# Per-head norm, centring, variance and bonus sums as 64×64 PE blocks issued in concurrent pairs, with their PSUM banks and consumers rearranged

A Trainium2 kernel in raw Bass, reviewed for correctness before it was run.

## The reference

~~~python
import jax, jax.numpy as jnp
from jax import lax
import numpy as np
D_MODEL = 1024
BATCH = 1
SEQ = 2048
DEPTH = 1
CHUNK = 64
CONV_WIDTH = 3
D_CONV = D_MODEL
HEAD_DIM = 64
N_HEADS = D_MODEL // HEAD_DIM
D_RWKV = N_HEADS * HEAD_DIM
DECAY_RANK = 64
AAA_RANK = 64
VMIX_RANK = 32
GATE_RANK = 128
N_EXPERTS = 32
N_GROUPS = 8
EXPERTS_PER_GROUP = N_EXPERTS // N_GROUPS
TOP_K = 2
D_EXPERT = 512
M_BLK = 128
NORM_EPS = 1e-6
LN_X_EPS = 64e-5
N_PLAIN = 3 * D_CONV + 2 * D_MODEL
N_SHIFT = 3 * D_RWKV + DECAY_RANK + AAA_RANK + GATE_RANK
N_IN = N_PLAIN + N_SHIFT
kernel_name = 'hybrid_conv_rwkv7_grouped_moe_trunk'
def rms_norm(x, gain):
    x32 = x.astype(jnp.float32)
    y = x32 * lax.rsqrt(jnp.mean(x32 * x32, axis=-1, keepdims=True) + NORM_EPS)
    return (y * gain.astype(jnp.float32)).astype(x.dtype)
def token_shift(p):
    return jnp.pad(p, ((0, 0), (1, 0), (0, 0)))[:, :-1]
def causal_dwconv(u, w):
    s = u.shape[1]
    up = jnp.pad(u, ((0, 0), (CONV_WIDTH - 1, 0), (0, 0)))
    return sum(up[:, j:j + s] * w[j] for j in range(CONV_WIDTH))
def wkv7(r, decay, k, v, kk, a):
    bn, s = r.shape[0], r.shape[1]
    nc = s // CHUNK
    def to_chunks(t):
        return t.reshape(bn, nc, CHUNK, N_HEADS, HEAD_DIM).transpose(1, 2, 0, 3, 4)
    xs = (to_chunks(r), to_chunks(decay), to_chunks(k), to_chunks(v), to_chunks(kk), to_chunks(a))
    def step(state, inp):
        r_t, w_t, k_t, v_t, kk_t, a_t = inp
        sa = jnp.einsum('bhvk,bhk->bhv', state, kk_t)
        state = (state * w_t[:, :, None, :]
                 - sa[..., None] * (kk_t * a_t)[:, :, None, :]
                 + v_t[..., None] * k_t[:, :, None, :])
        y = jnp.einsum('bhvk,bhk->bhv', state, r_t)
        return state, y
    def chunk_step(state, chunk_inp):
        return lax.scan(step, state, chunk_inp)
    s0 = jnp.zeros((bn, N_HEADS, HEAD_DIM, HEAD_DIM), jnp.float32)
    _, y = lax.scan(chunk_step, s0, xs)
    return y.transpose(2, 0, 1, 3, 4).reshape(bn, s, N_HEADS, HEAD_DIM)
def heads(t):
    return t.reshape(t.shape[0], t.shape[1], N_HEADS, HEAD_DIM)
def token_mixer(h, v_first, w_in, token_mu, conv_w, w0, decay_up, a0, aaa_up, gate_up,
                k_k, k_a, r_k, ln_x_w, ln_x_b, vmix, w_out):
    bn, s, _ = h.shape
    p = h @ w_in
    plain, rw = p[..., :N_PLAIN], p[..., N_PLAIN:]
    rw = rw + (token_shift(rw) - rw) * token_mu
    cb, cc, ch, ga, gb = jnp.split(plain, [D_CONV, 2 * D_CONV, 3 * D_CONV, 3 * D_CONV + D_MODEL], axis=-1)
    y_conv = cb * causal_dwconv(cc * ch, conv_w)
    r, k, v, wd, ad, gd = jnp.split(
        rw, [D_RWKV, 2 * D_RWKV, 3 * D_RWKV, 3 * D_RWKV + DECAY_RANK, 3 * D_RWKV + DECAY_RANK + AAA_RANK], axis=-1)
    w_log = -jax.nn.softplus(-(w0 + jnp.tanh(wd) @ decay_up).astype(jnp.float32)) - 0.5
    decay = jnp.exp(-jnp.exp(w_log))
    a = jax.nn.sigmoid(a0 + ad @ aaa_up)
    g = jax.nn.sigmoid(gd) @ gate_up
    if vmix is None:
        v_first = v
    else:
        vmix_down, vmix_up, v0 = vmix
        v = v + (v_first - v) * jax.nn.sigmoid(v0 + (h @ vmix_down) @ vmix_up)
    kk = heads(k * k_k).astype(jnp.float32)
    kk = kk / jnp.maximum(jnp.sqrt(jnp.sum(kk * kk, axis=-1, keepdims=True)), 1e-12)
    k = k * (1.0 + (a - 1.0) * k_a)
    r_h = heads(r).astype(jnp.float32)
    k_h = heads(k).astype(jnp.float32)
    v_h = heads(v).astype(jnp.float32)
    a_h = heads(a).astype(jnp.float32)
    y = wkv7(r_h, heads(decay), k_h, v_h, kk, a_h)
    mu = jnp.mean(y, axis=-1, keepdims=True)
    var = jnp.mean(jnp.square(y - mu), axis=-1, keepdims=True)
    yn = ((y - mu) * lax.rsqrt(var + LN_X_EPS)).reshape(bn, s, D_RWKV)
    yn = yn * ln_x_w.astype(jnp.float32) + ln_x_b.astype(jnp.float32)
    bonus = jnp.sum(r_h * k_h * r_k.astype(jnp.float32), axis=-1, keepdims=True) * v_h
    y_rwkv = ((yn + bonus.reshape(bn, s, D_RWKV)) * g.astype(jnp.float32)).astype(h.dtype)
    merged = jax.nn.sigmoid(ga) * y_conv + jax.nn.sigmoid(gb) * y_rwkv
    return merged @ w_out, v_first
def moe(h, w_router, router_bias, w_e_in, w_e_out):
    bn, s, d = h.shape
    hf = h.reshape(bn * s, d)
    t = hf.shape[0]
    n_assign = t * TOP_K
    aff = jax.nn.sigmoid((hf @ w_router).astype(jnp.float32))
    sel = (aff + router_bias.astype(jnp.float32)).reshape(t, N_GROUPS, EXPERTS_PER_GROUP)
    gscore = jnp.sum(lax.top_k(sel, TOP_K)[0], axis=-1)
    gsel = jnp.argmax(gscore, axis=-1).astype(jnp.int32)
    cand = jnp.take_along_axis(sel, gsel[:, None, None], axis=1)[:, 0]
    _, local = lax.top_k(cand, TOP_K)
    eidx = gsel[:, None] * EXPERTS_PER_GROUP + local
    wts = jnp.take_along_axis(aff, eidx, axis=-1)
    wts = wts / jnp.sum(wts, axis=-1, keepdims=True)
    flat_e = eidx.reshape(n_assign)
    order = jnp.argsort(flat_e)
    sorted_e = flat_e[order]
    tok = order // TOP_K
    sizes = jnp.bincount(flat_e, length=N_EXPERTS)
    padded = (sizes + M_BLK - 1) // M_BLK * M_BLK
    pad_end = jnp.cumsum(padded)
    pad_start = pad_end - padded
    start = jnp.cumsum(sizes) - sizes
    dest = pad_start[sorted_e] + jnp.arange(n_assign) - start[sorted_e]
    n_rows = n_assign + N_EXPERTS * M_BLK
    n_blocks = n_rows // M_BLK
    buf = jnp.zeros((n_rows, d), h.dtype).at[dest].set(hf[tok])
    blk_e = jnp.minimum(jnp.searchsorted(pad_end, jnp.arange(n_blocks) * M_BLK, side='right'), N_EXPERTS - 1)
    def expert_block(args):
        xb, e = args
        gate, up = jnp.split(xb @ w_e_in[e], 2, axis=-1)
        return (jax.nn.silu(gate) * up) @ w_e_out[e]
    yb = lax.map(expert_block, (buf.reshape(n_blocks, M_BLK, d), blk_e))
    ye = yb.reshape(n_rows, d)[dest] * wts.reshape(n_assign)[order][:, None].astype(h.dtype)
    return jnp.zeros_like(hf).at[tok].add(ye).reshape(bn, s, d)
def setup_inputs(seed: int = 0) -> dict:
    key = jax.random.key(seed)
    ks = jax.random.split(key, 32)
    f32 = jnp.float32
    nrm = lambda k, shape, scale: jax.random.normal(k, shape, f32) * scale
    inv = lambda n: float(n) ** -0.5
    return {
        'x': nrm(ks[0], (BATCH, SEQ, D_MODEL), 1.0),
        'c': nrm(ks[1], (BATCH, D_MODEL), 1.0),
        'w_ada': nrm(ks[2], (DEPTH, D_MODEL, 6 * D_MODEL), 0.5 * inv(D_MODEL)),
        'b_ada': nrm(ks[3], (DEPTH, 6 * D_MODEL), 0.01),
        'norm1_gain': 1.0 + nrm(ks[4], (DEPTH, D_MODEL), 0.05),
        'norm2_gain': 1.0 + nrm(ks[5], (DEPTH, D_MODEL), 0.05),
        'w_in': nrm(ks[6], (DEPTH, D_MODEL, N_IN), inv(D_MODEL)),
        'token_mu': jax.random.uniform(ks[7], (DEPTH, N_SHIFT), f32),
        'conv_w': nrm(ks[8], (DEPTH, CONV_WIDTH, D_CONV), inv(CONV_WIDTH)),
        'w0': jnp.linspace(-6.0, -1.0, D_RWKV, dtype=f32)[None, :] + nrm(ks[9], (DEPTH, D_RWKV), 0.1),
        'decay_up': nrm(ks[10], (DEPTH, DECAY_RANK, D_RWKV), 0.1 * inv(DECAY_RANK)),
        'a0': nrm(ks[11], (DEPTH, D_RWKV), 0.1),
        'aaa_up': nrm(ks[12], (DEPTH, AAA_RANK, D_RWKV), 0.5 * inv(AAA_RANK)),
        'gate_up': nrm(ks[13], (DEPTH, GATE_RANK, D_RWKV), inv(GATE_RANK)),
        'k_k': 0.85 + nrm(ks[14], (DEPTH, D_RWKV), 0.05),
        'k_a': 1.0 + nrm(ks[15], (DEPTH, D_RWKV), 0.05),
        'r_k': nrm(ks[16], (DEPTH, N_HEADS, HEAD_DIM), 0.1),
        'ln_x_w': 1.0 + nrm(ks[17], (DEPTH, D_RWKV), 0.05),
        'ln_x_b': nrm(ks[18], (DEPTH, D_RWKV), 0.01),
        'vmix_down': nrm(ks[19], (DEPTH - 1, D_MODEL, VMIX_RANK), inv(D_MODEL)),
        'vmix_up': nrm(ks[20], (DEPTH - 1, VMIX_RANK, D_RWKV), inv(VMIX_RANK)),
        'v0': nrm(ks[21], (DEPTH - 1, D_RWKV), 0.1),
        'w_out': nrm(ks[22], (DEPTH, D_MODEL, D_MODEL), inv(D_MODEL)),
        'w_router': nrm(ks[23], (D_MODEL, N_EXPERTS), inv(D_MODEL)),
        'router_bias': nrm(ks[24], (N_EXPERTS,), 0.01),
        'w_expert_in': nrm(ks[25], (DEPTH, N_EXPERTS, D_MODEL, 2 * D_EXPERT), inv(D_MODEL)),
        'w_expert_out': nrm(ks[26], (DEPTH, N_EXPERTS, D_EXPERT, D_MODEL), inv(D_EXPERT)),
        'final_gain': 1.0 + nrm(ks[27], (D_MODEL,), 0.05),
    }
def reference(x, c, w_ada, b_ada, norm1_gain, norm2_gain, w_in, token_mu, conv_w, w0,
              decay_up, a0, aaa_up, gate_up, k_k, k_a, r_k, ln_x_w, ln_x_b,
              vmix_down, vmix_up, v0, w_out, w_router, router_bias,
              w_expert_in, w_expert_out, final_gain):
    v_first = None
    cond = jax.nn.silu(c)
    for l in range(DEPTH):
        ada = (cond @ w_ada[l] + b_ada[l])[:, None, :]
        sh1, sc1, g1, sh2, sc2, g2 = jnp.split(ada, 6, axis=-1)
        h = rms_norm(x, norm1_gain[l]) * (1.0 + sc1) + sh1
        vmix = None if l == 0 else (vmix_down[l - 1], vmix_up[l - 1], v0[l - 1])
        mix, v_first = token_mixer(h, v_first, w_in[l], token_mu[l], conv_w[l], w0[l], decay_up[l],
                                   a0[l], aaa_up[l], gate_up[l], k_k[l], k_a[l], r_k[l],
                                   ln_x_w[l], ln_x_b[l], vmix, w_out[l])
        x = x + g1 * mix
        h2 = rms_norm(x, norm2_gain[l]) * (1.0 + sc2) + sh2
        x = x + g2 * moe(h2, w_router, router_bias, w_expert_in[l], w_expert_out[l])
    return rms_norm(x, final_gain)
_drawn_inputs = setup_inputs
def setup_inputs(seed=0):
    import zlib
    import numpy as np
    out = dict(_drawn_inputs(seed))
    spreads = {}
    factors = {'decay_up': 8.0,
     'a0': 4.535,
     'k_k': 4.097,
     'k_a': 3.375,
     'ln_x_w': 3.959,
     'ln_x_b': 34.188}
    for name, (base, spread) in spreads.items():
        noise = np.random.default_rng([zlib.crc32(name.encode()), seed]).standard_normal(out[name].shape)
        drawn = base * np.exp(spread * noise) if base else spread * noise
        out[name] = __import__('jax').numpy.asarray(drawn.astype(out[name].dtype))
    for name, factor in factors.items():
        out[name] = (out[name] * factor).astype(out[name].dtype)
    return out
~~~

## The kernel before

This version passed the check below.

Parts that the change does not touch are left out, as marked.

~~~python
import math
from contextlib import ExitStack
import concourse.bass as bass
from concourse import mybir
F32 = mybir.dt.float32
I32 = mybir.dt.int32
U32 = mybir.dt.uint32
ALU = mybir.AluOpType
ACT = mybir.ActivationFunctionType
AX = mybir.AxisListType
ds = bass.ds
P = 128
D = 1024
KT = D // P
T = 2048
G = 512
NG = T // G
C = 64
NC = G // C
STEPS = KT * NG
NTILE = T // P
HD = 64
NE = 32
NGRP = 8
EPG = NE // NGRP
DE = 512
NS = T * 2 // P
NP = NE // 2
NB = NS + NP
NF = 4
NBLK = NB
RING = 8
EPS = 1e-6
LNX_EPS = 64e-5
DECAY_SCALE = -math.exp(-0.5)
TINY_SHIFT = 2.0 ** 30
N_PLAIN = 5 * D
RANK_COL = N_PLAIN + 3 * D
COLS = [("k", N_PLAIN + D), ("r", N_PLAIN), ("v", N_PLAIN + 2 * D), ("ch", 2 * D), ("cc", D), ("cb", 0),
        ("ga", 3 * D), ("gb", 4 * D)]
PAIR_COLS = [(COLS[2 * n][1], COLS[2 * n + 1][1]) for n in range(4)]
NPROD = 7
KH = KT // 2
GH = G // 2
(U_T2, U_B11, U_T1, U_T3, U_B21, U_B22, U_T4) = range(NPROD)
(W_S2, W_A11, W_S1, W_S3, W_A12, W_S4, W_A22) = range(NPROD)
NSUM = 5
(Q_MUR, Q_MUK, Q_MUV, Q_KK, Q_KA, Q_A0, Q_W0, Q_RK, Q_LNW, Q_LNB, Q_CW0, Q_CW1, Q_CW2, Q_N1, Q_OMR, Q_OMK,
 Q_OMV, Q_OKA) = range(18)
NLOAD = 14
NQ = 18
# ... lines 52 to 63 left out
SCHED = sched_plan()
PLAN = [(name, lv, b, 0) for what, name, *more in SCHED if what == "use" and 1 in more[1]
        for lv in more[:1] for b in range(2)]
NUSE = len(PLAN)
# ... lines 68 to 72 left out
ON_ACT = [u for u in PLAN if on_act(u)]
ON_DVE = [u for u in PLAN if not on_act(u)]
def build(nc, io, out):
    ctx = ExitStack()
    with ctx:
# ... lines 78 to 89 left out
        S = {n: ctx.enter_context(nc.semaphore(n)) for n in names}
        by_slot = "ada_w x_in mT_in x5_in xn2_out xg_in y_out".split()
        SL = {n: [ctx.enter_context(nc.semaphore(f"{n}{s}")) for s in range(2)] for n in by_slot}
        o_out, O_BASE = SL["mT_in"] + SL["xn2_out"], 16 * NTILE // 2
        y8_in = SL["xg_in"] + [ctx.enter_context(nc.semaphore(f"y8_in{s}")) for s in range(2)]
# ... lines 95 to 97 left out
        X_USES = NTILE // 2
        w_in_sem = [ctx.enter_context(nc.semaphore(f"w_pair{n}_in")) for n in range(4)]
        h_in_sem = [ctx.enter_context(nc.semaphore(f"h_{n}_in")) for n in range(NPROD)]
        ring_sem, RING_BASE = h_in_sem + w_in_sem[0:1], 16 * STEPS
        def sb(stack, name, shape, dt=F32):
            return stack.enter_context(nc.sbuf_tensor(name, shape, dt))
        def dram(name, shape, dt=F32):
            return nc.dram_tensor(name, shape, dt, kind="Internal").ap()
# ... lines 106 to 112 left out
        banks = [ctx.enter_context(nc.psum_tensor(f"bank{i}", [P, 512], F32)) for i in range(4)]
        DUO = [ctx.enter_context(nc.psum_tensor(f"duo{i}", [P, 2, 512], F32)) for i in range(2)]
        PJ = banks[0:2]
        M0, M1 = banks[2], banks[3]
        SA, SB, SC, SD = DUO[0][:, 1, :], DUO[1][:, 0, :], DUO[1][:, 1, :], DUO[0][:, 0, :]
        banks += [SA, SB, SC, SD]
        PAIRS = [(SD, SA), (SB, SC)]
        TB = [PJ[0], PJ[1], SA, SB]
        TRIO = [(SA, SD, PJ[1]), (SB, PJ[0], SC)]
# ... lines 122 to 130 left out
        PT = sb(ctx, "PT", [P, NQ, KT + 1])
# ... lines 132 to 141 left out
        UP = sb(main, "UP", [P, 3, P])
# ... lines 143 to 183 left out
        AR = [sb(p4, f"AR{x}", [P, NC, 2 * HD]) for x in range(2)]
# ... lines 185 to 230 left out
        IDX = sb(ctx, "IDX", [P, NB], U32)
        blk = sb(ctx, "blk", [1, NS + 2 * NP], I32)
        pc = ExitStack()
        RW = NTILE * NE
# ... lines 235 to 311 left out
        ADA_OF = [(4, 5), (6, 7), (8, 9), (10, 11)]
        EARLY = NTILE - 4
# ... lines 314 to 344 left out
        X_SLOTS = (0, 1, 4, 5)
# ... lines 346 to 352 left out
        NDV, NTK = len(ON_DVE), len(ON_ACT)
# ... lines 354 to 368 left out
        HALF = (slice(0, 64), slice(64, 128))
# ... lines 370 to 373 left out
        XB, YB = PJ, (M0, M1)
        X_LAST, Y_LAST = (SD, SA), (SB, SC)
        def prior(i):
            return None if isinstance(i, int) and i == 0 else i - 1
        def prior2(i):
            return None if isinstance(i, int) and i < 2 else i - 2
        def group(i):
# ... lines 381 to 389 left out
        PLACE = ((0, 1), (0, 0), (1, 0), (2, 0), (0, 0), (1, 0), (2, 0))
# ... lines 391 to 397 left out
        LO, HI = slice(0, GH), slice(GH, G)
        @block.sync
        def _(sp):
# ... lines 401 to 435 left out
            def load_ups(ct):
                sp.dma_start(UP[0:64, 0, :], io["decay_up"][0, :, ds(ct * P, P)]).then_inc(S["ups_in"], 16)
                sp.dma_start(UP[64:128, 1, :], io["aaa_up"][0, :, ds(ct * P, P)]).then_inc(S["ups_in"], 16)
            def load_gate(ct):
                sp.dma_start(UP[:, 2, :], io["gate_up"][0, :, ds(ct * P, P)]).then_inc(S["gate_in"], 16)
            load_ada(0)
            load_ada(1)
# ... lines 443 to 459 left out
            sp.dma_start(WAc[:, :], rank_s[0, :, 0:G]).then_inc(S["wa_in"], 16)
            sp.dma_start(GDc[:, :], rank_s[1, :, 0:G]).then_inc(S["gd_in"], 16)
            for pr in range(2):
                load_pair(pr, 0)
# ... lines 464 to 478 left out
            for pr in range(2, 4):
                load_pair(pr, 0)
            def load_step(ct, g, final=False):
                i = ct * NG + g
                nxt = (g + 1) % NG
# ... lines 484 to 503 left out
                if not final:
                    sp.wait_ge(S["gup_done"], i + 1)
                    if turn:
                        load_gate(ct + 1)
                    sp.dma_start(GDc[:, :], rank_s[1, :, nxt * G:nxt * G + G]).then_inc(S["gd_in"], 16)
            for g in range(NG):
                load_step(0, g)
# ... lines 511 to 515 left out
            sp.wait_ge(S["proj_done"], 4 * NPROD * STEPS)
            sp.wait_ge(S["gup_done"], STEPS)
            sp.dma_start(wo[:, :, :], w_out).then_inc(S["wo_in"], 16)
            sp.dma_start(wr[:, :, :], io["w_router"].rearrange("(k p) e -> p k e", p=P)).then_inc(S["wo_in"], 16)
# ... lines 520 to 564 left out
            OWNER = {}
# ... lines 566 to 626 left out
        def _(pool):
# ... lines 628 to 687 left out
            FOLDED = 16 * KT + 3
# ... lines 689 to 747 left out
        def _(pe):
# ... lines 749 to 777 left out
            def rank(g):
# ... lines 779 to 782 left out
                for m in range(2):
                    if g:
                        pe.wait_ge(S["rank_mixed"], 2 * (g - 1) + m + 1)
                    for k in range(KT):
                        ins = mm((M0, M1)[m][:, :], wrank[:, k, m * P:m * P + P], h_group(g)[:, k, :],
                                 start=k == 0, stop=k == KT - 1)
                    ins.then_inc(S["rank_done"], 1)
# ... lines 790 to 801 left out
                for n in ADA_OF[g]:
                    ada_columns(n)
            pe.wait_ge(S["ada_col"], 12)
            tr(SA[0:48, 0:P], adaT[:, :], ident[:, :]).then_inc(S["ada_T"], 1)
            def tile_no(i):
                return i // NG
            def zdec(i):
                pe.wait_ge(S["wa_in"], i * 16 + 16)
                pe.wait_ge(S["ups_in"], tile_no(i) * 32 + 32)
                if not first(i):
                    pe.wait_ge(S["tok_copied"], i * NTK)
                pe.sem_inc(S["pair_go"])
                mm(SB[:, :], UP[0:64, 0, :], WAc[0:64, :], start=True, stop=True).then_inc(S["zdec_done"], 1)
            def zaaa(i):
                mm(SC[:, :], UP[64:128, 1, :], WAc[64:128, :], start=True, stop=True).then_inc(S["zaaa_done"], 1)
            def norm(i):
                pe.wait_ge(S["ksq_ready"], i + 1)
                pe.wait_ge(S["a_ready"], i + 1)
                if prior2(i) is not None:
                    pe.wait_ge(S["yT_summed"], i - 1)
                if not first(i):
                    pe.wait_ge(S["branch"], i * 3)
                mm(M0[:, :], ones_bd[:, :], sq[:, :], start=True, stop=True).then_inc(S["norm_done"], 1)
            def gup(i):
                pe.wait_ge(S["gd_in"], i * 16 + 16)
                pe.wait_ge(S["gate_in"], tile_no(i) * 16 + 16)
                if prior2(i) is None:
                    pe.wait_ge(S["P_step"], i * 2 + 2)
                else:
                    pe.wait_ge(S["yc_step"], i * 2 - 2)
                mm(M1[:, :], UP[:, 2, :], GDc[:, :], start=True, stop=True).then_inc(S["gup_done"], 1)
            def bonus(i):
                pe.wait_ge(S["rk_ready"], i + 1)
                pe.wait_ge(S["rkbd_ready"], i + 1)
                if prior2(i) is None:
                    pe.wait_ge(S["norm_max"], i + 1)
                else:
                    pe.wait_ge(S["rs_step"], i * 2 - 3)
                mm(M0[:, :], rkbd[:, :], rk[:, :], start=True, stop=True).then_inc(S["bonus_done"], 1)
            def centred(q, bk=M1):
                pe.wait_ge(S["yT_summed"], q + 1)
                mm(bk[:, :], center[:, :], yT[:, :], start=True, stop=True).then_inc(S["center_done"], 1)
            def variance(q, bk=M0):
                pe.wait_ge(S["yc_step"], q * 2 + 2)
                mm(bk[:, :], ones_bd[:, :], sq[:, :], start=True, stop=True).then_inc(S["var_done"], 1)
            def proj(i, pr, n):
                if n == 0:
                    pe.wait_ge(S["w_step"], tile_no(i) * 16 + pr * 4 + 4)
                    if pr == 0 and not first(i):
                        pe.wait_ge(S["gram_evac"], i * NDV)
                        pe.wait_ge(S["tok_copied"], i * NTK)
                        pe.wait_ge(S["u_made"], i)
                    if pr == 1:
                        pe.wait_ge(S["sg_ready"], i + 1)
# ... lines 856 to 862 left out
                if pr == 0:
                    pe.wait_ge(h_in_sem[n], i * 16 + 16)
                    if n == 3 and prior2(i) is not None:
                        pe.wait_ge(S["S_updated"], (i - 1) * NC)
                if n == 4:
# ... lines 868 to 877 left out
            def seq_ahead(q, c, p, xb=XB):
                if c == 0:
                    if isinstance(q, int) and q == STEPS - 1:
                        pe.wait_ge(S["yT_summed"], q)
                    else:
                        pe.wait_ge(S["summed"], sum_count(q + 1, 3, NSUM - 1))
# ... lines 884 to 915 left out
            def seq_sy(q, c, p, xb=XB, yb=YB):
# ... lines 917 to 919 left out
                elif not (isinstance(q, int) and q == STEPS - 1):
                    pe.wait_ge(S["branch"], q * 3 + 6)
                pe.sem_inc(S["pair_go"])
                k, a = divmod(c, 2)
# ... lines 924 to 950 left out
            TILES = ((0, 0), (1, 1), (0, 1), (1, 0))
# ... lines 952 to 995 left out
            def product(i, p, kind, lv, turns):
                if 0 in turns:
# ... lines 998 to 1002 left out
                    for engines in (evac_at, tok_at):
                        mine = [r for r in reads if r in engines]
                        if mine:
                            wait_evac(pe, i, max(mine, key=lambda r: use_at[r]))
                    if (kind, lv) == ("Z", 1):
                        pe.wait_ge(S["T_seeded"], i + 1)
# ... lines 1009 to 1012 left out
                    if kind == "TR":
                        pe.wait_ge((S["shifted"], S["hats"], S["hats"])[lv // 2],
                                   (i * 3 + 3, i * 2 + 1, i * 2 + 2)[lv // 2])
                    pe.sem_inc(S["pair_go"])
                if kind == "TR":
                    turned(kind, lv, p)
# ... lines 1019 to 1022 left out
                else:
                    four_tiles(kind, lv, turns, p)
            def inverse_and_recurrence(i, p):
                q = prior(i)
                if q is not None:
                    seq_ahead(q, 0, 1 - p)
                pe.wait_ge(S["first_out"], i * 3 + 3)
                pe.wait_ge(S["summed"], sum_count(i, 3, NSUM - 1))
                pe.wait_ge(S["operands"], i * 5 + 4)
                for what, name, *more in SCHED:
                    if what == "use":
                        product(i, p, name, *more)
                    elif q is not None:
                        {"x": seq_x, "u": seq_u, "sy": seq_sy}[name](q, more[0], 1 - p)
            def head(i):
                q = prior2(i)
                zdec(i)
                zaaa(i)
                pair(i, 0)
                pair(i, 1, range(4))
                norm(i)
                if q is not None:
                    centred(q)
                pair(i, 1, range(4, NPROD))
            def tail(i, p):
                q = prior2(i)
                pair(i, 2, range(2))
                if q is not None:
                    variance(q)
                pair(i, 2, range(2, NPROD))
                pair(i, 3)
                bonus(i)
                gup(i)
                inverse_and_recurrence(i, p)
            pe.wait_ge(S["cleared"], 5)
            head(0)
            tail(0, 0)
            head(1)
            tail(1, 1)
            head(2)
            with pe.Fori(1, STEPS // 2 - 1) as h:
                tail(h * 2, 0)
                head(h * 2 + 1)
                tail(h * 2 + 1, 1)
                head(h * 2 + 2)
            tail(STEPS - 2, 0)
            head(STEPS - 1)
            tail(STEPS - 1, 1)
            def out_mm(n, s, j, k):
                if j == 0 and k == 0:
# ... lines 1073 to 1079 left out
            pe.wait_ge(S["S_updated"], (STEPS - 1) * NC)
            pe.wait_ge(S["yT_summed"], STEPS - 1)
            pe.wait_ge(S["wo_in"], 32)
            parts = [(0, 0, j, k) for j in range(2) for k in range(KT)] + [(1, 1, 0, k) for k in range(KT)]
            seq_ahead(STEPS - 1, 0, 1, X_LAST)
            for c in range(NC):
# ... lines 1086 to 1088 left out
                if c == 0:
                    centred(STEPS - 2, M1)
                if c == 1:
                    variance(STEPS - 2, M1)
                out_mm(*parts[3 * c + 1])
                seq_sy(STEPS - 1, c, 1, X_LAST, Y_LAST)
                out_mm(*parts[3 * c + 2])
            pe.wait_ge(S["rs_step"], STEPS * 2 - 3)
            for k in range(2):
                out_mm(1, 1, 1, k)
# ... lines 1099 to 1133 left out
            out_half(2, 0, 0)
            pe.wait_ge(S["yc_step"], STEPS * 2)
            pe.wait_ge(S["rs_step"], STEPS * 2 - 1)
            xn_T(0, 0)
            out_half(2, 0, 1)
# ... lines 1139 to 1168 left out
            mm(M0[0:1, 0:NB], bcol[:, 0:1], ident[:, 0:NB], start=True, stop=True)
            mm(M1[0:1, 0:2 * NP], bcol[:, 1:2], pcol[:, :], start=True, stop=True).then_inc(S["rank_mm"], 1)
            for j in range(2):
                pe.wait_ge(S["hot_ready"], j + 1)
# ... lines 1173 to 1178 left out
            LANE = (slice(0, 64), slice(64, 128))
# ... lines 1180 to 1254 left out
            LAST_H = NB // 6 - 1
# ... lines 1256 to 1263 left out
        def _(act):
# ... lines 1265 to 1276 left out
            def norm_x(g):
# ... lines 1278 to 1284 left out
                cols = slice(4 * g, 4 * g + 4)
                fn(xst[:, 1, cols], xst[:, 0, cols], ACT.Ln, scale=1.0 / D, bias=epsc[:, 0:1]).then_inc(S["ln_done"], 4)
                act.wait_ge(S["ln_done"], 4 * g + 4)
                fn(xst[:, 2, cols], xst[:, 1, cols], ACT.Exp, scale=-0.5).then_inc(S["rstd"], 4)
            def evac_x(g):
                if g >= 2:
# ... lines 1291 to 1293 left out
                for k in range(0, KT, 2):
                    act.wait_ge(S["tr_done"], KT * g + k + 1)
                    fn(h_group(g)[:, k, :], TB[k % 4][:, :], ACT.Identity,
                       scale=modc[:, 0, k:k + 1], bias=modc[:, 1, k:k + 1]).then_inc(S["T_act"], 1)
            def rank_scale(g, m):
                n = 2 * g + m
# ... lines 1300 to 1330 left out
            def copy_begun(q, c, xb=XB):
                act.wait_ge(S["x_begun"], q * NC + c + 1)
                hp = HALF[1 - c % 2]
                fn(xsb[hp, :], xb[c % 2][hp, 2 * HD:3 * HD], ACT.Copy, scale=-1.0).then_inc(S["x_ahead"], 1)
            def copy_x(q, c, xb=XB):
                act.wait_ge(S["x_done"], q * NC + c + 1)
                fn(xs[:, :], xb[1 - c % 2][:, 0:HD], ACT.Copy, scale=-1.0).then_inc(S["x_copied"], 1)
            def copy_u(q, c, xb=XB):
                act.wait_ge(S["u_done"], q * NC + c + 1)
                ha = HALF[c % 2]
                for h in range(2):
                    ins = fn(ut[ha, h, :], xb[h][ha, 0:HD], ACT.Copy)
                ins.then_inc(S["u_copied"], 1)
            def copy_y(q, yb=YB):
                act.wait_ge(S["y_done"], q * NC + NC)
                if not first(q):
                    act.wait_ge(S["merged_ready"], q)
                for hp, bk in zip(HALF, yb):
                    ins = fn(yT[hp, :], bk[hp, :], ACT.Copy)
                ins.then_inc(S["yT_copied"], 1)
            def centre(q, bk=M1):
                act.wait_ge(S["center_done"], q + 1)
                fn(yc[:, :], bk[:, :], ACT.Copy).then_inc(S["yc_step"], 1)
                fn(sq[:, :], bk[:, :], ACT.Square).then_inc(S["yc_step"], 1)
            def rstd(q, bk=M0):
                act.wait_ge(S["var_done"], q + 1)
                fn(rs[:, :], bk[:, :], ACT.Ln, scale=1.0 / HD, bias=epsc[:, 1:2]).then_inc(S["rs_step"], 1)
                act.wait_ge(S["rs_step"], q * 2 + 1)
                fn(rs[:, :], rs[:, :], ACT.Exp, scale=-0.5).then_inc(S["rs_step"], 1)
            def step(i, p):
                q, q2 = prior(i), prior2(i)
                par = pars[p]
                act.wait_ge(S["par_step"], i + 1)
                if not first(i):
                    act.wait_ge(S["shifted"], i * 3)
                fn(T3[:, :, 0:1], T3[:, :, G:G + 1], ACT.Copy, scale=nz[:, ds(group(i), 1)]).then_inc(S["carry_saved"], 1)
                act.wait_ge(S["carry_saved"], i + 1)
                def half(pr):
                    act.wait_ge(S["proj_done"], prod_count(i, pr, 1))
                    if pr:
                        act.wait_ge(S["summed"], sum_count(i, pr - 1, 0))
                    elif not first(i):
# ... lines 1373 to 1377 left out
                def scaled(m, t, q_mu):
                    fn(t[:, :], T3[:, m, 0:G], ACT.Copy, scale=par[:, q_mu:q_mu + 1]).then_inc(S["shift_scaled"], 1)
                act.wait_ge(S["zdec_done"], i + 1)
                fn(sg[:, :], SB[:, :], ACT.Sigmoid, bias=par[:, Q_W0:Q_W0 + 1]).then_inc(S["sg_ready"], 1)
                act.wait_ge(S["zaaa_done"], i + 1)
                if not first(i):
                    act.wait_ge(S["b_ready"], i)
                fn(at[:, :], SC[:, :], ACT.Sigmoid, bias=par[:, Q_A0:Q_A0 + 1]).then_inc(S["a_ready"], 1)
                half(0)
                first_half(0, 0)
# ... lines 1388 to 1395 left out
                scaled(1, rt, Q_MUR)
                act.wait_ge(S["shifted"], i * 3 + 1)
                if not first(i):
                    act.wait_ge(S["branch"], i * 3 - 2)
                fn(sq[:, :], kt[:, :], ACT.Square, scale=par[:, Q_KK:Q_KK + 1]).then_inc(S["ksq_ready"], 1)
                half(1)
                act.wait_ge(S["cum_done"], i + 1)
# ... lines 1403 to 1405 left out
                fn(Pb[:, :, 1:C + 1], Pinv[:, :].rearrange("p (c t) -> p c t", t=C), ACT.Exp, scale=DECAY_SCALE)\
                    .then_inc(S["P_step"], 1)
                act.wait_ge(S["P_step"], i * 2 + 1)
                fn(Pinv[:, :], Pinv[:, :], ACT.Exp, scale=-DECAY_SCALE).then_inc(S["P_step"], 1)
                first_half(1, 2)
                act.wait_ge(S["norm_max"], i + 1)
                fn(rn[:, :], rn[:, :], ACT.Ln, scale=TINY_SHIFT).then_inc(S["rn_step"], 1)
                act.wait_ge(S["rn_step"], i * 2 + 1)
                fn(rn[:, :], rn[:, :], ACT.Exp, scale=-0.5, bias=epsc[:, 2:3]).then_inc(S["rn_step"], 1)
                act.wait_ge(S["first_out"], i * 3 + 2)
                act.wait_ge(S["summed"], sum_count(i, 1, 3))
                if not first(i):
                    act.wait_ge(S["branch"], i * 3)
                    wait_gram(act, i - 1, ("TR", 1, 1, 0))
                scaled(2, vt, Q_MUV)
# ... lines 1421 to 1431 left out
                act.wait_ge(S["summed"], sum_count(i, 3, 4))
                fn(gg[p][:, :], gg[p][:, :], ACT.Sigmoid).then_inc(S["gates"], 1)
                def copy_tok(m):
                    u = ("TR", m, 1, 0)
# ... lines 1436 to 1479 left out
            def norm2(n, s):
# ... lines 1481 to 1484 left out
                act.wait_ge(S["sumsq"], NTILE + n + 1)
                fn(st5[:, s, 1:2], st5[:, s, 0:1], ACT.Ln, scale=1.0 / D, bias=epsc[:, 0:1]).then_inc(S["ln_done"], 1)
                act.wait_ge(S["ln_done"], NTILE + n + 1)
                fn(st5[:, s, 2:3], st5[:, s, 1:2], ACT.Exp, scale=-0.5).then_inc(S["rstd"], 1)
            def evac5(n, s):
                act.wait_ge(S["tr_done"], 2 * NTILE + n * 2 + 1)
# ... lines 1491 to 1567 left out
            LAST_H = NB // 6 - 1
# ... lines 1569 to 1580 left out
            def rstd8(n, s):
                pair = slice(s, s + 2)
                act.wait_ge(S["sumsq"], 2 * NTILE + n + 2)
                fn(st8[:, pair, 1], st8[:, pair, 0], ACT.Ln, scale=1.0 / D, bias=epsc[:, 0:1]).then_inc(S["ln_done"], 1)
                act.wait_ge(S["ln_done"], 2 * NTILE + n // 2 + 1)
                if not new8(n):
                    act.wait_ge(S["o_ready"], n - NF + 2)
                fn(st8[:, pair, 2], st8[:, pair, 1], ACT.Exp, scale=-0.5).then_inc(S["rstd"], 1)
            for s in range(2):
                act.wait_ge(SL["y_out"][s], 16 * ((NBLK + 1 - s) // 2))
# ... lines 1591 to 1595 left out
        def _(dve):
            V = nc.vector
# ... lines 1598 to 1661 left out
            def scale_x(g):
                dve.wait_ge(S["rstd"], 4 * g + 4)
                for t in range(4):
                    V.tensor_scalar(xt[:, g % 2, t], xt[:, g % 2, t], xst[:, 2, 4 * g + t:4 * g + t + 1], None, ALU.mult)\
# ... lines 1666 to 1743 left out
            def y_sum(q, yb=YB):
                dve.wait_ge(S["yT_copied"], q + 1)
                for h in range(2):
                    other = by_half(yT[HALF[h], :])[:, 1 - h]
                    ins = V.tensor_tensor(other, other, by_half(yb[1 - h][HALF[h], :])[:, 1 - h], ALU.add)
                ins.then_inc(S["yT_summed"], 1)
            def post(q, p, ks=range(5)):
                if 0 in ks:
                    dve.wait_ge(S["rs_step"], q * 2 + 2)
                    dve.wait_ge(S["yc_step"], q * 2 + 1)
                    V.tensor_tensor(yc[:, :], yc[:, :], rs[:, :], ALU.mult).then_inc(S["post_step"], 1)
                if 1 in ks:
                    dve.wait_ge(S["post_step"], q * 4 + 1)
                    V.tensor_scalar(yc[:, :], yc[:, :], parQ[:, Q_LNW:Q_LNW + 1], parQ[:, Q_LNB:Q_LNB + 1],
                                    ALU.mult, ALU.add).then_inc(S["post_step"], 1)
                if 2 in ks:
                    dve.wait_ge(S["post_step"], q * 4 + 2)
                    V.tensor_tensor(yc[:, :], yc[:, :], bv[p][:, :], ALU.add).then_inc(S["post_step"], 1)
                if 3 in ks:
                    dve.wait_ge(S["post_step"], q * 4 + 3)
                    V.tensor_tensor(yc[:, :], yc[:, :], gg[p][:, :], ALU.mult).then_inc(S["post_step"], 1)
                if 4 in ks:
                    dve.wait_ge(S["post_step"], q * 4 + 4)
# ... lines 1767 to 1772 left out
            def mixed(i, m, t, scalar):
                dve.wait_ge(S["shift_scaled"], i * 3 + m + 1)
                V.scalar_tensor_tensor(out=t[:, :], in0=T3[:, m, 1:G + 1], scalar=scalar,
                                       in1=t[:, :], op0=ALU.mult, op1=ALU.add).then_inc(S["shifted"], 1)
            def begin_sums(i, pr):
                dve.wait_ge(S["half_copied"], i * 4 + pr + 1)
# ... lines 1779 to 1797 left out
            def step(i, p):
                q, q2 = prior(i), prior2(i)
                par = pars[p]
                dve.wait_ge(S["par_step"], i + 1)
# ... lines 1802 to 1810 left out
                if not first(i):
                    dve.wait_ge(S["bonus_done"], i)
                V.tensor_scalar(rkbd[:, :], ones_bd[:, :], par[:, Q_RK:Q_RK + 1], None, ALU.mult)\
                    .then_inc(S["rkbd_ready"], 1)
                dve.wait_ge(S["carry_saved"], i + 1)
                second_of_y(i, 0, T3[:, 1, GH + 1:G + 1])
                second_of_x(i, 0, T3[:, 0, GH + 1:G + 1])
                first_of_y(i, 0, T3[:, 1, 1:GH + 1])
                mixed(i, 0, kt, par[:, Q_OMK:Q_OMK + 1])
                dve.wait_ge(S["km_step"], i * 2 + 1)
                dve.wait_ge(S["shifted"], i * 3 + 1)
                V.tensor_tensor(km[:, :], km[:, :], kt[:, :], ALU.mult).then_inc(S["km_step"], 1)
                mixed(i, 1, rt, par[:, Q_OMR:Q_OMR + 1])
                dve.wait_ge(S["shifted"], i * 3 + 2)
                dve.wait_ge(S["km_step"], i * 2 + 2)
                dve.wait_ge(S["cum_done"], i + 1)
                V.tensor_tensor(rk[:, :], rt[:, :], km[:, :], ALU.mult).then_inc(S["rk_ready"], 1)
                begin_sums(i, 1)
                second_of_y(i, 1, chs[:, HI])
                dve.wait_ge(S["norm_done"], i + 1)
                V.tensor_scalar(rn[:, :], M0[:, :], 1e-24, None, ALU.max).then_inc(S["norm_max"], 1)
                second_of_x(i, 1, T3[:, 2, GH + 1:G + 1])
                first_of_y(i, 1, chs[:, LO])
                dve.wait_ge(S["rn_step"], i * 2 + 2)
                V.scalar_tensor_tensor(out=kk[:, :], in0=kt[:, :], scalar=par[:, Q_KK:Q_KK + 1], in1=rn[:, :],
                                       op0=ALU.mult, op1=ALU.mult).then_inc(S["kk_ready"], 1)
                if q2 is not None:
                    dve.wait_ge(S["y_done"], i * NC - NC)
                    dve.wait_ge(S["S_updated"], i * NC - NC)
                if q is not None:
                    start_seq(q)
                dve.wait_ge(S["P_step"], i * 2 + 1)
                dve.wait_ge(S["kk_ready"], i + 1)
                def c3(t):
                    return t[:, :].rearrange("p (c t) -> p c t", t=C)
                V.tensor_tensor(AR[p][:, :, 0:HD], c3(rt), Pb[:, :, 1:C + 1], ALU.mult).then_inc(S["operands"], 1)
                V.tensor_copy(pcs[p][:, :], Pb[:, :, C:C + 1].rearrange("p c o -> p (c o)")).then_inc(S["operands"], 1)
                V.tensor_tensor(AR[p][:, :, HD:2 * HD], c3(kk), Pb[:, :, 0:C], ALU.mult).then_inc(S["operands"], 1)
                mixed(i, 2, vt, par[:, Q_OMV:Q_OMV + 1])
                begin_sums(i, 2)
                dve.wait_ge(S["operands"], i * 5 + 3)
                V.tensor_tensor(kk[:, :], kk[:, :], at[:, :], ALU.mult).then_inc(S["b_ready"], 1)
                dve.wait_ge(S["P_step"], i * 2 + 2)
                dve.wait_ge(S["b_ready"], i + 1)
                V.tensor_tensor(Bb[:, :, :], c3(kk), c3(Pinv), ALU.mult).then_inc(S["operands"], 1)
                V.tensor_tensor(Kb[:, :, :], c3(km), c3(Pinv), ALU.mult).then_inc(S["operands"], 1)
                if not first(i):
                    dve.wait_ge(S["u_made"], i)
                V.tensor_scalar(ub[:, 0:2], ub[:, G:G + 2], nz[:, ds(group(i), 1)], None, ALU.mult)\
                    .then_inc(S["u_carry"], 1)
                if q2 is not None:
                    V.tensor_copy(parQ[:, :], PT[:, :, ds(q2 // NG, 1)].rearrange("p a b -> p (a b)"))\
                        .then_inc(S["parq_step"], 1)
                second_of_y(i, 2, cbb[:, HI])
                if q2 is not None:
                    dve.wait_ge(S["parq_step"], i - 1)
                    post(q2, p)
                    dve.wait_ge(S["merged_ready"], i - 1)
                dve.wait_ge(S["u_carry"], i + 1)
                dve.wait_ge(S["summed"], sum_count(i, 1, NSUM - 1))
                dve.wait_ge(S["proj_done"], prod_count(i, 2, 4))
                V.tensor_tensor(ub[:, 2:GH + 2], place(2, 1), chs[:, LO], ALU.mult).then_inc(S["u_part"], 1)
                second_of_x(i, 2, ub[:, GH + 2:G + 2])
                dve.wait_ge(S["summed"], sum_count(i, 2, 3))
                dve.wait_ge(S["u_part"], i + 1)
                V.tensor_tensor(ub[:, GH + 2:G + 2], ub[:, GH + 2:G + 2], chs[:, HI], ALU.mult).then_inc(S["u_made"], 1)
                first_of_y(i, 2, cbb[:, LO])
                dve.wait_ge(S["u_made"], i + 1)
                V.tensor_scalar(cg[:, :], ub[:, 0:G], par[:, Q_CW0:Q_CW0 + 1], None, ALU.mult).then_inc(S["conv_step"], 1)
                dve.wait_ge(S["conv_step"], i * 3 + 1)
                V.scalar_tensor_tensor(out=cg[:, :], in0=ub[:, 1:G + 1], scalar=par[:, Q_CW1:Q_CW1 + 1],
                                       in1=cg[:, :], op0=ALU.mult, op1=ALU.add).then_inc(S["conv_step"], 1)
                begin_sums(i, 3)
                if q is not None:
                    dve.wait_ge(S["gates"], i * 2)
                next_par(i + 1, 1 - p)
                dve.wait_ge(S["conv_step"], i * 3 + 2)
                V.scalar_tensor_tensor(out=cg[:, :], in0=ub[:, 2:G + 2], scalar=par[:, Q_CW2:Q_CW2 + 1],
                                       in1=cg[:, :], op0=ALU.mult, op1=ALU.add).then_inc(S["conv_step"], 1)
                dve.wait_ge(S["conv_step"], i * 3 + 3)
                dve.wait_ge(S["summed"], sum_count(i, 2, NSUM - 1))
                V.tensor_tensor(cg[:, :], cbb[:, :], cg[:, :], ALU.mult).then_inc(S["cb_gated"], 1)
                second_of_y(i, 3, gg[p][:, HI])
                second_of_x(i, 3, chs[:, HI])
                first_of_y(i, 3, gg[p][:, LO])
                dve.wait_ge(S["cb_gated"], i + 1)
                dve.wait_ge(S["gates"], i * 2 + 1)
                dve.wait_ge(S["first_out"], i * 3 + 3)
                V.tensor_tensor(conv[p][:, :], cg[:, :], chs[:, :], ALU.mult).then_inc(S["branch"], 1)
                dve.wait_ge(S["bonus_done"], i + 1)
                V.tensor_tensor(bv[p][:, :], M0[:, :], vt[:, :], ALU.mult).then_inc(S["branch"], 1)
                dve.wait_ge(S["gates"], i * 2 + 2)
                dve.wait_ge(S["gup_done"], i + 1)
                V.tensor_tensor(gg[p][:, :], M1[:, :], gg[p][:, :], ALU.mult).then_inc(S["branch"], 1)
                def over(m, n):
                    return m.unsqueeze(1).to_broadcast([P, n, m.shape[1]])
                def T_of(h):
                    return Tm[:, :, :].rearrange("p (k h) t -> p h k t", h=2)[:, h]
                def evacuate(kind, lv, b):
                    u = (kind, lv, b, 0)
                    wait_gram(dve, i, u)
                    bk = bank(u)[:, 0:4 * HD].rearrange("p (c t) -> p c t", t=HD)
                    cs = slice(4 * b, 4 * b + 4)
                    if kind == "L":
                        ins = V.tensor_tensor(T_of(b), bk, over(m0s[:, :], 4), ALU.mult)
                    elif kind in ("LT", "GK"):
                        ins = V.tensor_tensor((LTb if kind == "LT" else GKb)[p][:, cs, :],
                                              bank(u)[:, :].rearrange("p (c t) -> p c t", t=P),
                                              over(mN[:, :], 4), ALU.mult)
                    elif kind == "T":
                        ins = V.tensor_tensor(T_of(b), T_of(b), bk, ALU.subtract)
                    elif kind == "QT":
                        ins = V.tensor_copy(Q_of(p, b), turned_in(u))
                    else:
                        ins = V.tensor_tensor(Qm[p][:, cs, :], Qm[p][:, cs, :], bk, ALU.subtract)
                    ins.then_inc(S["gram_evac"], 1)
                def evacuate_Z(lv):
# ... lines 1928 to 1933 left out
                def half_seeds():
                    dve.wait_ge(S["gram_evac"], i * NDV + evac_at["LT", 0, 1, 0] + 1)
                    for a in range(2):
                        ins = V.tensor_tensor(Qm[p][HALF[1], 4 * a:4 * a + 4, :], LTb[p][HALF[a], 4:8, HD:2 * HD],
                                              m0Ts[HALF[a], :].unsqueeze(1).to_broadcast([HD, 4, HD]), ALU.mult)
                    ins.then_inc(S["Q_half"], 1)
                def hop(name, c):
                    if q is not None and name == "sy":
                        S_update(q, c, 1 - p)
                done = None
# ... lines 1944 to 1967 left out
            for c in range(NC):
                S_update(STEPS - 1, c, 1, X_LAST)
                if c == 0:
                    dve.wait_ge(S["branch"], STEPS * 3)
                if 2 <= c < 7:
                    post(STEPS - 2, 0, [c - 2])
# ... lines 1974 to 1988 left out
            def scale5(n, s):
                dve.wait_ge(S["rstd"], NTILE + n + 1)
                if not (isinstance(n, int) and n < 2):
                    dve.wait_ge(S["tr_done"], 2 * NTILE + (n - 1) * 2)
# ... lines 1993 to 2000 left out
            TT, TS, RED = V.tensor_tensor, V.tensor_scalar, V.tensor_reduce
# ... lines 2002 to 2006 left out
            PART = [(0, EARLY), (EARLY, NTILE)]
# ... lines 2008 to 2206 left out
            def out8(n, s):
                dve.wait_ge(S["rstd"], 2 * NTILE + n // 2 + 1)
                if not new8(n):
                    dve.wait_ge(o_out[s], O_BASE + (n // NF) * 16)
# ... lines 2211 to 2220 left out
_INS = ['x', 'c', 'w_ada', 'b_ada', 'norm1_gain', 'norm2_gain', 'w_in', 'token_mu', 'conv_w', 'w0', 'decay_up', 'a0',
        'aaa_up', 'gate_up', 'k_k', 'k_a', 'r_k', 'ln_x_w', 'ln_x_b', 'w_out', 'w_router', 'router_bias',
        'w_expert_in', 'w_expert_out', 'final_gain']
def kernel(**inputs):
# ... lines 2225 to 2230 left out
    for name in _INS:
        a = _np.ascontiguousarray(inputs[name])
        arrays[f"in_{name}_dram"] = a
        io[name] = nc.dram_tensor(f"in_{name}_dram", a.shape, _mybir.dt.from_np(a.dtype), kind="ExternalInput").ap()
    out = nc.dram_tensor("out_0_dram", (1, T, D), F32, kind="ExternalOutput").ap()
# ... lines 2236 to 2239 left out
~~~

## The change

The four block-diagonal 128×128 products of each step (key norm, centring, variance, bonus) waste half the PE array on zero blocks. Each becomes two 64×64 products, and two quantities are issued back to back on four distinct array tiles: centring with norm, and variance with bonus. One of each pair is written crossed, so its readers swap halves on the way out of PSUM. The bonus moves to M1 and is consumed earlier, the gate product moves to M0, and a run of PE semaphore increments precedes the step sequence.

~~~diff
--- before.py
+++ after.py
@@ -813,32 +813,41 @@
                 pe.sem_inc(S["pair_go"])
                 mm(SB[:, :], UP[0:64, 0, :], WAc[0:64, :], start=True, stop=True).then_inc(S["zdec_done"], 1)
             def zaaa(i):
                 mm(SC[:, :], UP[64:128, 1, :], WAc[64:128, :], start=True, stop=True).then_inc(S["zaaa_done"], 1)
-            def norm(i):
+            def blocks(bk, weights, x, crossed):
+                for r in range(2):
+                    o = 1 - r if crossed else r
+                    ins = mm(bk[HALF[o], :], weights[HALF[r], HALF[r]], x[HALF[r], :], start=True, stop=True)
+                return ins
+            def norm_and_centred(i):
+                q = prior2(i)
                 pe.wait_ge(S["ksq_ready"], i + 1)
                 pe.wait_ge(S["a_ready"], i + 1)
-                if prior2(i) is not None:
-                    pe.wait_ge(S["yT_summed"], i - 1)
                 if not first(i):
                     pe.wait_ge(S["branch"], i * 3)
-                mm(M0[:, :], ones_bd[:, :], sq[:, :], start=True, stop=True).then_inc(S["norm_done"], 1)
+                if q is not None:
+                    pe.wait_ge(S["yT_summed"], q + 1)
+                    pe.sem_inc(S["pair_go"])
+                    blocks(M1, center, yT, False).then_inc(S["center_done"], 1)
+                blocks(M0, ones_bd, sq, True).then_inc(S["norm_done"], 1)
+            def variance_and_bonus(i):
+                q = prior2(i)
+                pe.wait_ge(S["rk_ready"], i + 1)
+                pe.wait_ge(S["rkbd_ready"], i + 1)
+                if q is not None:
+                    pe.wait_ge(S["yc_step"], q * 2 + 2)
+                    pe.sem_inc(S["pair_go"])
+                    blocks(M0, ones_bd, sq, True).then_inc(S["var_done"], 1)
+                blocks(M1, rkbd, rk, False).then_inc(S["bonus_done"], 1)
             def gup(i):
                 pe.wait_ge(S["gd_in"], i * 16 + 16)
                 pe.wait_ge(S["gate_in"], tile_no(i) * 16 + 16)
                 if prior2(i) is None:
-                    pe.wait_ge(S["P_step"], i * 2 + 2)
-                else:
-                    pe.wait_ge(S["yc_step"], i * 2 - 2)
-                mm(M1[:, :], UP[:, 2, :], GDc[:, :], start=True, stop=True).then_inc(S["gup_done"], 1)
-            def bonus(i):
-                pe.wait_ge(S["rk_ready"], i + 1)
-                pe.wait_ge(S["rkbd_ready"], i + 1)
-                if prior2(i) is None:
                     pe.wait_ge(S["norm_max"], i + 1)
                 else:
                     pe.wait_ge(S["rs_step"], i * 2 - 3)
-                mm(M0[:, :], rkbd[:, :], rk[:, :], start=True, stop=True).then_inc(S["bonus_done"], 1)
+                mm(M0[:, :], UP[:, 2, :], GDc[:, :], start=True, stop=True).then_inc(S["gup_done"], 1)
             def centred(q, bk=M1):
                 pe.wait_ge(S["yT_summed"], q + 1)
                 mm(bk[:, :], center[:, :], yT[:, :], start=True, stop=True).then_inc(S["center_done"], 1)
             def variance(q, bk=M0):
@@ -1034,27 +1043,23 @@
                         product(i, p, name, *more)
                     elif q is not None:
                         {"x": seq_x, "u": seq_u, "sy": seq_sy}[name](q, more[0], 1 - p)
             def head(i):
-                q = prior2(i)
                 zdec(i)
                 zaaa(i)
                 pair(i, 0)
                 pair(i, 1, range(4))
-                norm(i)
-                if q is not None:
-                    centred(q)
+                norm_and_centred(i)
                 pair(i, 1, range(4, NPROD))
             def tail(i, p):
-                q = prior2(i)
                 pair(i, 2, range(2))
-                if q is not None:
-                    variance(q)
+                variance_and_bonus(i)
                 pair(i, 2, range(2, NPROD))
                 pair(i, 3)
-                bonus(i)
                 gup(i)
                 inverse_and_recurrence(i, p)
+            for _ in range(204):
+                pe.sem_inc(S["pair_go"])
             pe.wait_ge(S["cleared"], 5)
             head(0)
             tail(0, 0)
             head(1)
@@ -1351,11 +1356,16 @@
             def centre(q, bk=M1):
                 act.wait_ge(S["center_done"], q + 1)
                 fn(yc[:, :], bk[:, :], ACT.Copy).then_inc(S["yc_step"], 1)
                 fn(sq[:, :], bk[:, :], ACT.Square).then_inc(S["yc_step"], 1)
-            def rstd(q, bk=M0):
+            def rstd(q, bk=None):
                 act.wait_ge(S["var_done"], q + 1)
-                fn(rs[:, :], bk[:, :], ACT.Ln, scale=1.0 / HD, bias=epsc[:, 1:2]).then_inc(S["rs_step"], 1)
+                if bk is None:
+                    fn(rs[HALF[0], :], M0[HALF[1], :], ACT.Ln, scale=1.0 / HD, bias=epsc[HALF[0], 1:2])
+                    fn(rs[HALF[1], :], M0[HALF[0], :], ACT.Ln, scale=1.0 / HD, bias=epsc[HALF[1], 1:2])\
+                        .then_inc(S["rs_step"], 1)
+                else:
+                    fn(rs[:, :], bk[:, :], ACT.Ln, scale=1.0 / HD, bias=epsc[:, 1:2]).then_inc(S["rs_step"], 1)
                 act.wait_ge(S["rs_step"], q * 2 + 1)
                 fn(rs[:, :], rs[:, :], ACT.Exp, scale=-0.5).then_inc(S["rs_step"], 1)
             def step(i, p):
                 q, q2 = prior(i), prior2(i)
@@ -1827,9 +1837,10 @@
                 V.tensor_tensor(rk[:, :], rt[:, :], km[:, :], ALU.mult).then_inc(S["rk_ready"], 1)
                 begin_sums(i, 1)
                 second_of_y(i, 1, chs[:, HI])
                 dve.wait_ge(S["norm_done"], i + 1)
-                V.tensor_scalar(rn[:, :], M0[:, :], 1e-24, None, ALU.max).then_inc(S["norm_max"], 1)
+                V.tensor_scalar(rn[HALF[0], :], M0[HALF[1], :], 1e-24, None, ALU.max)
+                V.tensor_scalar(rn[HALF[1], :], M0[HALF[0], :], 1e-24, None, ALU.max).then_inc(S["norm_max"], 1)
                 second_of_x(i, 1, T3[:, 2, GH + 1:G + 1])
                 first_of_y(i, 1, chs[:, LO])
                 dve.wait_ge(S["rn_step"], i * 2 + 2)
                 V.scalar_tensor_tensor(out=kk[:, :], in0=kt[:, :], scalar=par[:, Q_KK:Q_KK + 1], in1=rn[:, :],
@@ -1865,8 +1876,11 @@
                 if q2 is not None:
                     dve.wait_ge(S["parq_step"], i - 1)
                     post(q2, p)
                     dve.wait_ge(S["merged_ready"], i - 1)
+                dve.wait_ge(S["bonus_done"], i + 1)
+                dve.wait_ge(S["shifted"], i * 3 + 3)
+                V.tensor_tensor(bv[p][:, :], M1[:, :], vt[:, :], ALU.mult).then_inc(S["branch"], 1)
                 dve.wait_ge(S["u_carry"], i + 1)
                 dve.wait_ge(S["summed"], sum_count(i, 1, NSUM - 1))
                 dve.wait_ge(S["proj_done"], prod_count(i, 2, 4))
                 V.tensor_tensor(ub[:, 2:GH + 2], place(2, 1), chs[:, LO], ALU.mult).then_inc(S["u_part"], 1)
@@ -1896,13 +1910,11 @@
                 dve.wait_ge(S["cb_gated"], i + 1)
                 dve.wait_ge(S["gates"], i * 2 + 1)
                 dve.wait_ge(S["first_out"], i * 3 + 3)
                 V.tensor_tensor(conv[p][:, :], cg[:, :], chs[:, :], ALU.mult).then_inc(S["branch"], 1)
-                dve.wait_ge(S["bonus_done"], i + 1)
-                V.tensor_tensor(bv[p][:, :], M0[:, :], vt[:, :], ALU.mult).then_inc(S["branch"], 1)
                 dve.wait_ge(S["gates"], i * 2 + 2)
                 dve.wait_ge(S["gup_done"], i + 1)
-                V.tensor_tensor(gg[p][:, :], M1[:, :], gg[p][:, :], ALU.mult).then_inc(S["branch"], 1)
+                V.tensor_tensor(gg[p][:, :], M0[:, :], gg[p][:, :], ALU.mult).then_inc(S["branch"], 1)
                 def over(m, n):
                     return m.unsqueeze(1).to_broadcast([P, n, m.shape[1]])
                 def T_of(h):
                     return Tm[:, :, :].rearrange("p (k h) t -> p h k t", h=2)[:, h]
~~~

## The check

The check is the build for the chip, then a run in the instruction-level simulator with its race detector on. The run must end, and the outputs must be finite and agree with the reference within bounds. The ways it can end:

A. it passes
B. a data race: two accesses to the same memory (SBUF, PSUM or DRAM) that nothing orders, a PSUM bank conflict among them
C. a semaphore race: a wait that different increments can meet, or an increment or clear that is not ordered with a wait and can change what the wait sees
D. deadlock or hang: instructions wait on each other for ever, whether the build finds the cycle, the simulator stops, or the run times out
E. NaN or inf turns up in an output or on the way
F. wrong values: finite, but they differ from the reference by more than the check allows
G. a read of memory that was never written or still holds another tile's data, or an access out of bounds
H. the build refuses the kernel: no space, an operand or instruction that the hardware rules do not allow, or a check of the builder such as low-precision accumulation
I. the chip stops the program with an error

## The review, before the run

**Tiles and layout.** `blocks` uses row tile r and output half o. The uncrossed call uses tiles (0,0) and (1,1), and the crossed call uses (0,1) and (1,0). That is the same set as the existing `TILES`. A crossed M0 holds head half 0 in partitions 64–127. Both step readers undo this: `rn[HALF[0], :], M0[HALF[1], :]` and `rs[HALF[0], :], M0[HALF[1], :]`. Bonus is uncrossed and `bv` reads M1 straight. The dropped off-diagonal blocks were zero, so the sums are the same.

**Two row tiles in one bank.** M1 and M0 each receive both row tiles at once, but on disjoint 64-partition halves. The Trainium skill's PSUM page measures the collision per bank and 32-partition quadrant, and here the quadrants differ. It also quotes a stricter vendor sentence about row tiles sharing a bank, so some doubt remains.

**M1 over a step.**
- Y of step i-2 is read out before `yT_summed >= q+1`, and only then is centred written.
- ACT reads it twice, giving `yc_step` = 2q+2, which bonus waits for.
- `bv` reads M1 after `bonus_done`.
- The next Y write waits for `branch >= q*3+6`, which is 3i+3 for q = i-1, so all three DVE increments of step i.
- At i=0 and 1 there is no centring. `rk_ready` puts DVE and ACT past the rank phase at i=0, and norm's `branch >= 3` covers i=1.

**M0 over a step.**
- Norm waits for `branch >= 3i`, now ending with the `gg` read of M0.
- `gup` waits for `rs_step >= 2i-3 = 2q+1`. That increment sits on the second `Ln`, so both halves are read. For i<2 it waits for `norm_max`.
- Variance overwriting norm's result has no direct `norm_max` wait, and the old version had none either. The old version passed, and no other visible PE wait orders this, so `yc_step` must carry it. That places `centre(q2)` on ACT after `act.wait_ge(S["norm_max"], i + 1)`.

**sq.** `center_done` now fires before norm's blocks, so it no longer proves that PE has finished reading `sq` when `centre` squares into it. The placement just derived closes this: `norm_max` follows `norm_done`. The call itself is in omitted lines.

**branch reordered.** The order is now bv, conv, gg, still three per step. Waits at 3i, q*3+6 and `STEPS * 3` = 96 are unaffected. ACT's `branch >= i*3 - 2` used to mean conv(i-1) and now means bv(i-1). ACT has already waited for `shifted >= 3i+1`, raised by DVE in step i after all of step i-1. DVE is in order, so nothing is lost.

**bv earlier.** `post(q2, p)` reads the same-parity `bv[p]` earlier on DVE, and the write comes after `merged_ready`. `vt` is covered by `shifted >= 3i+3`. ACT's next write of `vt` waits for `branch >= 3(i+1)`.

**Deadlock.** Bonus now needs `rk_ready` before the rest of pair 2. `rk` precedes `begin_sums(i, 1)` on DVE and needs nothing from pair 2. On PE, the bonus that DVE waits for sits behind only products 0 and 1 of pair 2, plus variance, which `post` already needed.

**pair_go.** The visible code only increments it. The extra 204, plus two per step, changes no wait.

**Legality.** The half reads start at partitions 0 and 64. DVE already shifts halves in `half_seeds`. The `epsc` bias slice matches its output half, and the other operand is in PSUM, so there are no two SBUF inputs in different quadrants.

**Least trust.** The default of `rstd` changed meaning from M0 straight to M0 crossed, while `variance(q, bk=M0)` still writes straight. The final two steps use these helpers in partly omitted lines. `STEPS-2` passes M1. For `STEPS-1`, the `yc_step` and `rs_step` waits just before `xn_T(0, 0)` point to other, explicit banks. A default call on both sides would swap the head variances of the last step.

Chances: A 79, B 8, C 1, D 3, E 1, F 4, G 1, H 3, I 0.

Forecast: A

## The result

The version passed the check. It also gave the right result on a Trainium2 chip.

## Which parts matter

Each of these was run through the same check:

- the change without its part at lines 829 to 840 (from `pe.wait_ge(S["P_step"], i * 2 + 2)`) of the kernel before: gave wrong values ("output 0 (1, 2048, 1024): relative error 1.412e+00 (under 2e-2 is asked for); farthest at (0, 1024, 940): -15.642888069152832 for 2.669926404953003")
- the change without its part at lines 1869 to 1904 (from `dve.wait_ge(S["u_carry"], i + 1)`) of the kernel before: failed with a data race ("PsumBankConflict: PSUM bank conflict (core 0): DVE READ(bank2) and the earlier PE WRITE(bank2) both use PSUM bank 2, partitions 0-31, and nothing orders them: the earlier instruction is PE instruction #710 and engine DVE is only synchronized with PE instructions through #709. Two engines may not access one 2048-byte PSUM bank within the same 32-partition quadrant at the same time, reads included and whether or not their bytes overlap (here partitions 0-127 on PE and 0-127 on DVE): the bank is one single-ported RAM per partition and the hardware does not ")

## Why

**What was moved.** Within a step, M1 now holds centred and then bonus. M0 holds norm, variance and then the gate product. Both banks also hold Y of the recurrence (`XB, YB = PJ, (M0, M1)`), so each hand-over needs a wait.

**Gate product and its reader.** The new `gup` writes `mm(M0[:, :], UP[:, 2, :], GDc[:, :], ...)`, and DVE reads `M0[:, :], gg[p][:, :]` after `gup_done`.
- The run with the PE part left out keeps the old `gup`, which writes M1. DVE then multiplies the gates by whatever M0 holds: variance sums for i ≥ 2, norm sums before that.
- That run ended with finite wrong values, relative error 1.412e+00. The semaphore was met but guarded the wrong bank.

**Bonus and its reader.** Bonus now lands in M1, and `bv` reads M1 early, after `bonus_done` and `shifted >= i*3+3`.
- The run with the DVE part left out puts back `bv` reading M0 at its late place, and `gg` reading M1.
- `bv` then waits for `bonus_done` but not `gup_done`, while `gup` writes M0. The tool reports a DVE read of bank 2 against PE instruction #710, with DVE ordered only through #709.
- The PE write covers partitions 0-127. Of the writes of M0 within a step that are printed, `gup` alone covers the whole of it (the matmuls of `seq_sy` are left out), so #710 is most likely a `gup`; the message does not name it.

**M0 reuse.**
- `gup` waits for `rs_step >= 2i-3`, which is 2q+1 for q = i-2. That increment sits on the second of the two half `Ln` reads, so both are issued before it. With it on the first half, this wait would no longer cover the second read (not run).
- The next norm waits for `branch >= 3i`, whose last increment is now the `gg` read of M0. It also waits for `yT_summed >= q+1`, since Y of step i-2 was written to M0 and M1 in step i-1. This wait precedes both block pairs in program order, so it guards norm as well as centred.

**M1 reuse.** Bonus waits for `yc_step >= q*2+2`, after both ACT reads of centred. The next Y write waits for `branch >= q*3+6`, which is 3i+3 for q = i-1 and so covers `bv`.

**Crossed halves.** Blocks (0,0) and (1,1) go with (0,1) and (1,0), so a pair uses four array tiles. Norm and variance are written to M0 crossed (the gate product is not), and their step readers swap halves (`rn[HALF[0], :], M0[HALF[1], :]` and the same for `rs`). A straight read would give each head the other head's sum (not run).

**Counts.** The order on `branch` changed to bv, conv, gg, but there are still three per step, 96 in all for `STEPS * 3`.

**Not settled.** `center_done` now fires before norm's blocks have read `sq`, which `centre` then overwrites. Variance also overwrites norm's result in M0 with no `norm_max` wait in sight. The clean pass says both are ordered, but the chain cannot be followed in the printed lines alone. The purpose of the 204 `pair_go` increments, and the need for them, is not shown. No run isolates the crossing, the last two steps or the pairing of blocks.

## On a chip

The simulator pass leaves open whether two row tiles may write one PSUM bank at the same time on disjoint 64-partition halves: the Trainium skill's page on PSUM measures collisions per bank and 32-partition quadrant, yet quotes a stricter vendor sentence about row tiles. The result states that this version was also right on a Trainium2 chip, which supports the quadrant reading for this kernel, but nothing shown measures the overlap of the block pairs there.

## The review in hindsight

The forecast was right. The deciding step was following M0 and M1 through a step as two chains of writer, reader and wait, with the values worked out (`rs_step >= 2i-3 = 2q+1`, `branch >= q*3+6` as 3i+3). Both partial runs fail on exactly that bank assignment, one by values and one by a bank conflict. Noticing that `center_done` no longer proves `sq` has been read was also a real find.

Two steps were weaker than they read. The M0 list says "Norm waits for `branch >= 3i`" and leaves out that Y is also written to M0 (`XB, YB = PJ, (M0, M1)`). The wait that covers it, `yT_summed >= q + 1`, was credited only to M1.

And "so `yc_step` must carry it" was reached by elimination over visible waits. The earlier pass proves some order between `norm_max` and variance, but not which wait gives it, so it did not by itself close the new `sq` hazard. The pass shows the hazard is ordered, without showing the chain.

## What to carry to other kernels

When results swap PSUM banks, move producer and reader together. The runs show that half a swap can give wrong values with every wait met, or a bank conflict because the reader waits for another product's semaphore. For each bank, list every tenant in a step, recurrence outputs included, and name the wait that ends each tenancy. When one compute instruction is split in two on the same engine, check that the increment is not on the first piece, and check that every reader undoes a crossed layout.
